# A change to a kernel

A Trainium2 kernel in raw Bass. Each change is traced through the code before it is run; then its result is given, and at the end why.

## The inputs

From the reference program:

~~~python
D_MODEL = 1024
BATCH = 1
SEQ = 2048
DEPTH = 1
DEC_BATCH = 8
DEC_SEQ = 16
PAST_LEN = 512
CHUNK = 64
D_MIX = 2 * D_MODEL
D_SSM = D_MIX // 2
SSD_HEAD_DIM = 64
N_SSD_HEADS = D_SSM // SSD_HEAD_DIM
N_SSD_GROUPS = 2
D_STATE = 128
CONV_W = 4
CONV_DIM = D_SSM + 2 * N_SSD_GROUPS * D_STATE
D_ATT = D_MIX - D_SSM
ATT_HEAD_DIM = 128
N_ATT_HEADS = D_ATT // ATT_HEAD_DIM
N_KV_HEADS = 2
IDX_HEADS = 8
IDX_DIM = 64
TOPK_MAX = 256
Q_BLOCK = 128
ALPHA = (2.0 * DEPTH) ** 0.25
BETA = (8.0 * DEPTH) ** -0.25
LN_EPS = 1e-5
RMS_EPS = 1e-5
SPLITS = (D_SSM,
          CONV_DIM,
          N_SSD_HEADS,
          N_ATT_HEADS * ATT_HEAD_DIM,
          N_KV_HEADS * ATT_HEAD_DIM,
          N_KV_HEADS * ATT_HEAD_DIM,
          D_ATT,
          IDX_HEADS * IDX_DIM,
          IDX_DIM,
          IDX_HEADS)
D_IN = sum(SPLITS)
kernel_name = 'hybrid_ssd_dsa_streaming_step'
F32 = jnp.float32
_drawn_inputs = setup_inputs
def setup_inputs(seed: int = 0) -> dict:
    key = jax.random.key(seed)
    ks = jax.random.split(key, 18)
    nrm = jax.random.normal
    dt0 = jnp.exp(jax.random.uniform(ks[9], (N_SSD_HEADS,), minval=math.log(1e-3), maxval=math.log(1e-1)))
    return {
        'x_prompt': nrm(ks[0], (BATCH, SEQ, D_MODEL), F32),
        'x_sample': nrm(ks[1], (DEC_BATCH, DEC_SEQ, D_MODEL), F32),
        'cache_k': nrm(ks[2], (DEC_BATCH, PAST_LEN, N_KV_HEADS, ATT_HEAD_DIM), F32),
        'cache_v': nrm(ks[3], (DEC_BATCH, PAST_LEN, N_KV_HEADS, ATT_HEAD_DIM), F32),
        'cache_kidx': nrm(ks[4], (DEC_BATCH, PAST_LEN, IDX_DIM), F32),
        'state_ssm': 0.1 * nrm(ks[5], (DEC_BATCH, N_SSD_HEADS, SSD_HEAD_DIM, D_STATE), F32),
        'state_conv': nrm(ks[6], (DEC_BATCH, CONV_W - 1, CONV_DIM), F32),
        'w_in': nrm(ks[7], (D_MODEL, D_IN), F32) * D_MODEL ** -0.5,
        'conv_w': nrm(ks[8], (CONV_W, CONV_DIM), F32) * CONV_W ** -0.5,
        'conv_b': 0.01 * nrm(ks[10], (CONV_DIM,), F32),
        'dt_bias': dt0 + jnp.log(-jnp.expm1(-dt0)),
        'a_log': jnp.log(jax.random.uniform(ks[11], (N_SSD_HEADS,), minval=1.0, maxval=16.0)),
        'd_skip': 1.0 + 0.1 * nrm(ks[12], (N_SSD_HEADS,), F32),
        'ssd_norm_w': 1.0 + 0.1 * nrm(ks[13], (D_SSM,), F32),
        'w_out': nrm(ks[14], (D_MIX, D_MODEL), F32) * (D_MIX ** -0.5) * BETA,
        'ln_g': 1.0 + 0.1 * nrm(ks[15], (D_MODEL,), F32),
        'ln_b': 0.01 * nrm(ks[16], (D_MODEL,), F32),
    }
def setup_inputs(seed=0):
    import zlib
    import numpy as np
    out = dict(_drawn_inputs(seed))
    spreads = {}
    factors = {'conv_b': 3.419, 'd_skip': 2.823, 'ln_b': 5.74}
    for name, (base, spread) in spreads.items():
        noise = np.random.default_rng([zlib.crc32(name.encode()), seed]).standard_normal(out[name].shape)
        drawn = base * np.exp(spread * noise) if base else spread * noise
        out[name] = __import__('jax').numpy.asarray(drawn.astype(out[name].dtype))
    for name, factor in factors.items():
        out[name] = (out[name] * factor).astype(out[name].dtype)
    return out
~~~

## The kernel

This version passes the check below. Parts that the changes do not touch are left out, as marked.

~~~python
from contextlib import ExitStack
import numpy as np
import concourse.bass as bass
from concourse import mybir
from concourse.alu_op_type import AluOpType as ALU
F32 = mybir.dt.float32
BF16 = mybir.dt.bfloat16
I32 = mybir.dt.int32
F32R = mybir.dt.float32r
ACT = mybir.ActivationFunctionType
P = 128
D = 1024
SEQ = 2048
# ... lines 14 to 16 left out
H, HP, NS = 16, 64, 128
DS = H * HP
CONVC = DS + 4 * NS
AH, HD, KVG = 8, 128, 2
IH, ID = 8, 64
TOPK = 256
TOPK_S = (PAST + NT) // 4
LS = PAST + NT
# ... lines 25 to 28 left out
KT = D // P
TILES = SEQ // P
ST = TILES
TOK = SEQ + P
C_ZS, C_XBC, C_DT, C_Q, C_K, C_V, C_ZA, C_QI, C_KI, C_WI = (
    0, 1024, 2560, 2576, 3600, 3856, 4112, 5136, 5648, 5712)
D_IN = 5720
CUTS = [(c, min(512, TOK - c)) for c in range(0, TOK, 512)]
PARTS = [(0, 0), (1, 0), (0, 1)]
SEL0 = TOPK // P
SEL = [ST] + list(range(SEL0, TILES))
def keys_of(t):
    return LS if t == ST else P * (t + 1)
SOFF = {}
# ... lines 43 to 55 left out
CONV_ROWS = NB * 3 + 4 + 1
# ... lines 57 to 73 left out
def wait(eng, sem, value):
    if value > 0:
        eng.wait_ge(sem, value)
SBUF_END = 229344
class Build:
    def __init__(self, nc, ins, outs):
# ... lines 80 to 89 left out
        self.v_p, self.v_s = (a.rearrange("b s g d -> (b s) (g d)") for a in (self.v_p, self.v_s))
        self.ki_p, self.ki_s = self.ki_p.rearrange("b s d -> (b s) d"), self.ki_s.rearrange("b s d -> (b s) d")
        self.featT = nc.dram_tensor("featT", [22, P, TOK], F32).ap()
        self.gate_s = nc.dram_tensor("gate_s", [TOK, DS], F32).ap()
        self.gate_a = nc.dram_tensor("gate_a", [TOK, DS], F32).ap()
        self.x_conv = nc.dram_tensor("x_conv", [DS // P, P, TOK], F32).ap()
        self.y_ssd = nc.dram_tensor("y_ssd", [TOK, DS], F32).ap()
        self.x_parts = nc.dram_tensor("x_parts", [2, P, KT, TOK], F32).ap()
        self.y_att = nc.dram_tensor("y_att", [TOK, DS], F32).ap()
    def mask(self, t):
        m = self.S[:, 0:(SALL + 1) // 2].bitcast(BF16)
        return m[:, SOFF[t]:SOFF[t] + keys_of(t)]
    def map(self, stage, offset):
        nc, at = self.nc, [offset]
        def place(name, shape, dt=F32):
            n = int(np.prod(shape[1:])) * (2 if dt in (BF16, mybir.dt.int16) else 4)
            t = nc.alloc_sbuf_tensor_at(f"{stage}_{name}", shape, dt, offset=self.base + at[0])
            at[0] += -(-n // 32) * 32
            assert self.base + at[0] <= SBUF_END, (stage, name, at[0])
            place.end = at[0]
            return t
        return place
    def x_tile(self, t):
        return self.x_s if t == ST else self.x_p[t * P:(t + 1) * P, :]
    def w_cols(self, c, n):
        return self.w_rows[:, :, c:c + n]
def semaphores(nc, ctx):
    def sem(name):
        s = ctx.enter_context(nc.semaphore(name))
        ctx.callback(nc.gpsimd.sem_clear, s)
        return s
    return sem
def stage_index_proj(nc, b):
    with ExitStack() as ctx:
        sem = semaphores(nc, ctx)
# ... lines 125 to 147 stand in the diff
                sp.dma_start(b.ident[:, :], b.ins["c_ident"]).then_inc(c_in, 16)
                def load(t):
                    wait(sp, x_turned, t - 2)
# ... lines 151 to 159 stand in the diff
            def _(pool):
                def store_keys(j):
                    n = len(tiles_of[j])
                    pool.wait_ge(ki_out, j + 1)
                    if j == NC - 1:
                        pool.dma_start(b.ki_s, kst[:, j % 2, 0, :]).then_inc(ki_st[j % 2], 16)
                    else:
                        pool.dma_start(b.ki_p[j * 512:(j + 1) * 512, :].rearrange("(n p) d -> p n d", p=P),
# ... lines 168 to 210 stand in the diff
                        if n >= 3:
                            fq = n - 3 - (n - 3) // 5
                            if (n - 3) % 5 < 4:
                                pe.wait_ge(q_hi, 2 * (fq + 1))
                                pe.wait_ge(q_lo, 2 * (fq + 1))
# ... lines 216 to 243 stand in the diff
                        if f < 4:
                            for r in range(2):
# ... lines 246 to 259 stand in the diff
                    n = len(tiles_of[j])
# ... lines 261 to 290 stand in the diff
                dve.wait_ge(dw_out, NC + 1)
def stage_scores(nc, b):
    with ExitStack() as ctx:
        sem = semaphores(nc, ctx)
        PS, S = b.PS, b.S
        m = b.map("scores", b.par_end)
        relu = m("relu", [P, 4, 512])
        kiS = m("kiS", [P, 2, NB, LS], F32R)
        qpad = m("qpad", [P, 2, NB, P], F32R)
        kc = S[:, SALL - 2048:SALL].rearrange("p (n c) -> p n c", c=ID)
        rows = relu[0:CONV_ROWS, 0:3, :].rearrange("p n c -> p (n c)")
        rows_in, par_turned, par_out = sem("rows_in"), sem("par_turned"), sem("par_out")
        kc_in, kc_turned, kc_hi, kc_lo = sem("kc_in"), sem("kc_turned"), sem("kc_hi"), sem("kc_lo")
        pad_zero, pad_done, new_done = sem("pad_zero"), sem("pad_done"), sem("new_done")
        sim_ready, relu_done, acc_done = sem("sim_ready"), sem("relu_done"), sem("acc_done")
        items = [(t, c, w) for t in SEL for c, w in even_pieces(keys_of(t))]
        n_s = IH * len(even_pieces(LS))
        units = [(item, h, len(items[i:i + 2])) for i in range(0, len(items), 2)
                 for h in range(IH) for item in items[i:i + 2]]
        with nc.Block() as block:
            @block.sync
            def _(sp):
                sp.dma_start(kc, b.cache_kidx.rearrange("b (k p) d -> p (b k) d", p=P)).then_inc(kc_in, 16)
                sp.dma_start(rows[0:NB * 3, :], b.ins["state_conv"].rearrange("b j c -> (b j) c")
                             ).then_inc(rows_in, 16)
                sp.dma_start(rows[NB * 3:NB * 3 + 4, :], b.ins["conv_w"]).then_inc(rows_in, 16)
                sp.dma_start(rows[NB * 3 + 4:, :], b.ins["conv_b"].unsqueeze(0)).then_inc(rows_in, 16)
            @block.tensor
            def _(pe):
                pe.wait_ge(kc_in, 16)
                for s in range(NB):
                    wait(pe, kc_lo, s - 1)
                    for i in range(4):
                        last = nc.tensor.transpose(PS[0:ID, s % 2, i * P:(i + 1) * P], kc[:, 4 * s + i, :],
                                                   b.ident[:, :])
                    last.then_inc(kc_turned, 1)
                pe.wait_ge(rows_in, 48)
                for f in range(CONVC // P):
                    last = nc.tensor.transpose(PS[:, 7, f * CONV_ROWS:(f + 1) * CONV_ROWS],
                                               rows[:, f * P:(f + 1) * P], b.ident[0:CONV_ROWS, 0:CONV_ROWS])
# ... lines 331 to 334 left out
                for n, ((t, c0, w), h, _) in enumerate(units):
                    wait(pe, relu_done, n - 7)
                    out = PS[:, n % 8, 0:w]
                    if t == ST:
                        pe.wait_ge(pad_done, n + 1)
                        for s in range(NB):
                            for part in range(2):
                                last = nc.tensor.matmul(out, qpad[:, n % 2, s, :], kiS[:, part, s, c0:c0 + w],
                                                        start=(s == 0 and part == 0),
                                                        stop=(s == NB - 1 and part == 1))
                    else:
                        for part in range(2):
                            last = nc.tensor.matmul(out, b.qs[:, h, t * P:(t + 1) * P], b.ks[:, part, c0:c0 + w],
                                                    start=(part == 0), stop=(part == 1))
                    last.then_inc(sim_ready, 1)
            @block.scalar
            def _(act):
                for s in range(NB):
                    act.wait_ge(kc_turned, s + 1)
                    for r in range(2):
                        last = nc.scalar.copy(kiS[r * ID:(r + 1) * ID, 0, s, 0:PAST], PS[0:ID, s % 2, :])
# ... lines 356 to 359 left out
                for n, ((t, c0, w), h, _) in enumerate(units):
                    act.wait_ge(sim_ready, n + 1)
                    wait(act, acc_done, n - 3)
                    nc.scalar.activation(relu[:, n % 4, 0:w], PS[:, n % 8, 0:w], ACT.Relu, scale=ID ** -0.5
                                         ).then_inc(relu_done, 1)
            @block.vector
            def _(dve):
                v = nc.vector
                for part in range(2):
                    v.tensor_copy(kiS[:, part, :, PAST:LS], b.ks[:, part, SEQ:TOK].rearrange("p (b t) -> p b t", b=NB)
                                  ).then_inc(new_done, 1)
                for s in range(NB):
                    dve.wait_ge(kc_hi, s + 1)
                    for r in range(2):
                        last = v.tensor_tensor(kiS[r * ID:(r + 1) * ID, 1, s, 0:PAST], PS[0:ID, s % 2, :],
                                               kiS[0:ID, 0, s, 0:PAST], ALU.subtract)
                    last.then_inc(kc_lo, 1)
                for n, ((t, c0, w), h, turns) in enumerate(units):
# ... lines 378 to 387 left out
                for t in range(SEL0, TILES):
                    end = SOFF[t] + keys_of(t)
                    v.memset(S[0:CHUNK, end - CHUNK:end], FLOOR)
            @block.gpsimd
            def _(pool):
                nc.gpsimd.memset(qpad[:].bitcast(F32), 0.0).then_inc(pad_zero, 1)
                pool.wait_ge(pad_zero, 1)
                for n in range(n_s):
                    if n >= 2:
                        pool.wait_ge(sim_ready, n - 1)
                    for s in range(NB):
                        last = nc.gpsimd.tensor_copy(qpad[:, n % 2, s, s * NT:(s + 1) * NT],
                                                     b.qs[:, units[n][1], SEQ + s * NT:SEQ + (s + 1) * NT])
                    last.then_inc(pad_done, 1)
def stage_project(nc, b):
    with ExitStack() as ctx:
        sem = semaphores(nc, ctx)
        PS, S = b.PS, b.S
        m = b.map("project", b.work)
        HALF = [(0, 9), (9, TILES + 1)]
        HW = 9 * P
        xp = [m("xh3", [P, KT, HW], F32R), m("xl3", [P, KT, HW], F32R)]
        raw = m("raw3", [P, 2, 4, 2 * P])
        wp = [m("wh3", [P, 2, KT, 2 * P], F32R), m("wl3", [P, 2, KT, 2 * P], F32R)]
# ... lines 412 to 426 left out
        raw_in = [sem("raw_in0"), sem("raw_in1")]
        w_hi, w_lo = sem("w_hi"), sem("w_lo")
        x_in = [sem(f"x_in{i}") for i in range(3)]
        proj, proj_out = sem("proj"), sem("proj_out")
        st_out = [nc.alloc_semaphore(name=f"st_out{i}") for i in range(4)]
# ... lines 432 to 440 left out
        cols = fcols + tcols
# ... lines 442 to 462 left out
        with nc.Block() as block:
            @block.sync
            def _(sp):
                def load_x(hf, cuts):
                    t0, t1 = HALF[hf]
                    for k, (c0, w) in enumerate(even_pieces((t1 - t0) * P)):
                        if k not in cuts:
                            continue
                        if hf:
                            sp.wait_ge(proj, used[NBLK // 2 - 2] + (c0 + w) // P)
                        for i in range(2):
                            sp.dma_start(xp[i][:, :, c0:c0 + w].bitcast(F32),
                                         b.x_parts[i, :, :, t0 * P + c0:t0 * P + c0 + w]).then_inc(x_in[k], 16)
# ... lines 476 to 484 left out
                for dst, src in ((dtb, "dt_bias"), (aneg, "a_log")):
                    sp.dma_start(dst[:, :], b.ins[src].partition_broadcast(P)).then_inc(dt_in, 16)
                for blk in range(NBLK):
# ... lines 488 to 502 left out
                    for kh in range(2):
                        wait(sp, w_lo, 2 * blk + kh - 1)
                        sp.dma_start(raw[:, kh], b.w_rows[:, 4 * kh:4 * kh + 4, cols[blk % len(cols)]:
                                                          cols[blk % len(cols)] + 2 * P]).then_inc(raw_in[kh], 16)
# ... lines 507 to 511 left out
            def _(pe):
                r = 0
                for blk in range(NBLK):
                    hf, n = blk // len(cols), blk % len(cols)
                    pe.wait_ge(w_hi, 2 * blk + 2)
                    pe.wait_ge(w_lo, 2 * blk + 2)
                    while r < used[blk]:
                        _, _, kind, i, c0, w = outs[r]
                        wait(pe, proj_out, r - 7)
                        if n == 0 and i == 0:
                            k = r - (used[blk - 1] if blk else 0)
                            pe.wait_ge(x_in[k], 32 * (hf + 1))
# ... lines 524 to 533 left out
                        last.then_inc(proj, 1)
                        r += 1
            @block.scalar
            def _(act):
                def high(blk):
                    if blk < NBLK:
                        if blk >= 2:
                            act.wait_ge(proj, used[blk - 2])
                        for kh in range(2):
                            act.wait_ge(raw_in[kh], 16 * (blk + 1))
                            nc.scalar.copy(wp[0][:, blk % 2, 4 * kh:4 * kh + 4, :], raw[:, kh]).then_inc(w_hi, 1)
# ... lines 545 to 547 left out
                for blk in range(NBLK):
# ... lines 549 to 557 left out
                    while r < used[blk]:
                        _, n, kind, i, c0, w = outs[r]
                        act.wait_ge(proj, r + 1)
                        wait(act, st_out[r % 4], 16 * (r // 4))
                        dst, src = st[:, r % 4, 0:w], PS[:, r % 8, 0:w]
# ... lines 563 to 570 left out
            def _(pool):
                def low(blk):
                    if blk < NBLK:
                        for kh in range(2):
                            pool.wait_ge(w_hi, 2 * blk + kh + 1)
                            nc.gpsimd.tensor_tensor(wp[1][:, blk % 2, 4 * kh:4 * kh + 4, :], raw[:, kh],
                                                    wp[0][:, blk % 2, 4 * kh:4 * kh + 4, :], ALU.subtract
                                                    ).then_inc(w_lo, 1)
# ... lines 579 to 590 left out
            def _(dve):
# ... lines 592 to 638 left out
                v.tensor_tensor(room[:, :], want[:, :], above[:, :], ALU.subtract).then_inc(sel, 1)
# ... lines 640 to 666 left out
                v.tensor_tensor(dt, dt, dtb[:, :].unsqueeze(1).to_broadcast([P, NTL, H]), ALU.add).then_inc(pre_v, 1)
# ... lines 668 to 687 left out
def stage_conv(nc, b):
    with ExitStack() as ctx:
        sem = semaphores(nc, ctx)
        sb = b.map("conv", b.free)
        PS = b.PS
# ... lines 693 to 700 left out
        tok_in, x_in = [sem("tok_in0"), sem("tok_in1")], [sem(f"x_in{i}") for i in range(3)]
# ... lines 702 to 705 left out
        with nc.Block() as block:
            @block.sync
            def _(sp):
# ... lines 709 to 713 left out
                def load_x(f):
                    wait(sp, turned, 5 * (f - 2))
                    sp.dma_start(x[:, f % 3, :], b.x_conv[f]).then_inc(x_in[f % 3], 16)
# ... lines 717 to 725 left out
                for i in range(NF // 4):
                    sp.wait_ge(l_out, i + 1)
                    cols = slice(512 * i, 512 * (i + 1))
                    sp.dma_start(b.conv_p.rearrange("b j c -> (b j) c")[:, cols], ends[i][0:3, :]).then_inc(l_st, 16)
                    sp.dma_start(b.conv_s.rearrange("b j c -> (b j) c")[:, cols], ends[i][3:27, :]).then_inc(l_st, 16)
# ... lines 731 to 748 left out
            def _(act):
                def rows_out(f):
                    for j, (t0, n) in enumerate(GRP):
                        act.wait_ge(turned, 5 * f + j + 1)
                        nc.scalar.copy(b.xtok[:, t0:t0 + n, f * P:(f + 1) * P],
                                       PS[:, 1 + j, 0:n * P].rearrange("p (n c) -> p n c", c=P)).then_inc(turned_out, 1)
# ... lines 755 to 757 left out
                for f in range(XF):
                    act.wait_ge(x_in[f % 3], 16 * (f // 3 + 1))
# ... lines 760 to 779 left out
def stage_ssd(nc, b):
    with ExitStack() as ctx:
        sem = semaphores(nc, ctx)
        sb = b.map("ssd", b.free)
        PS = b.PS
# ... lines 785 to 807 left out
        c_in, sn_in = sem("c_in"), sem("sn_in")
# ... lines 809 to 826 left out
        with nc.Block() as block:
            @block.sync
            def _(sp):
                for dst, src in ((upto, "c_upto"), (all_, "c_all"), (later, "c_later"), (seq, "c_seq")):
                    sp.dma_start(dst[:], b.ins[src]).then_inc(c_in, 16)
                sp.dma_start(dsk[:, :], b.ins["d_skip"].partition_broadcast(P)).then_inc(c_in, 16)
# ... lines 833 to 857 left out
            def _(pe):
                mm = nc.tensor.matmul
                pe.wait_ge(c_in, 16 * 5)
                def head(t):
                    v, cols = int(t == ST), slice(t * P, (t + 1) * P)
# ... lines 863 to 885 left out
                for t in range(NTL):
                    cols = slice(t * P, (t + 1) * P)
# ... lines 888 to 1008 left out
            def _(dve):
                v = nc.vector
                dve.wait_ge(c_in, 16 * 5)
                v.memset(b.eps[:, :], EPS)
                v.memset(St[:, :], 0.0).then_inc(s_new, 1)
                def cums(t):
                    dve.wait_ge(head_ready, t + 1)
                    wait(dve, ex_ready, t - 2)
                    v.tensor_copy(e3[:, t % 3, H:3 * H], PS[:, 6, 0:2 * H]).then_inc(cum_in, 1)
# ... lines 1018 to 1041 left out
                for t in range(NTL):
# ... lines 1043 to 1055 left out
                    v.tensor_tensor(heads(y[:, :]), heads(PS[:, 4:6, :].rearrange("p a c -> p (a c)")),
                                    bc(ex[:, t % 3, H:2 * H], HP), ALU.mult).then_inc(yo_used, 1)
# ... lines 1058 to 1085 left out
            def _(pool):
                gp = nc.gpsimd
                pool.wait_ge(c_in, 16 * 5)
# ... lines 1089 to 1129 left out
def stage_attend(nc, b):
    with ExitStack() as ctx:
        sem = semaphores(nc, ctx)
        PS = b.PS
# ... lines 1134 to 1150 left out
        c_in, c_zero, c_cast = sem("c_in"), sem("c_zero"), sem("c_cast")
        kv_in, kv_hi, kv_lo = [sem(f"kv_in{j}") for j in range(TILES // 4)], sem("kv_hi"), sem("kv_lo")
        q_in, q_hi, q_lo = sem("q_in"), sem("q_hi"), sem("q_lo")
# ... lines 1154 to 1204 left out
        with nc.Block() as block:
            @block.sync
            def _(sp):
# ... lines 1208 to 1216 left out
                sp.dma_start(lg[0:3, 4, 0:SEQ], b.ins["c_pos"]).then_inc(c_in, 16)
                sp.dma_start(lg[0:3, 5, 0:AH * P], b.ins["c_slope"][:, 0].rearrange("r h c -> r (h c)")
                             ).then_inc(c_in, 16)
                sp.dma_start(lg[:, 5, AH * P:2 * AH * P], b.ins["c_near"].rearrange("p h c -> p (h c)")
                             ).then_inc(c_in, 16)
                def load_q(n):
                    t, g = n // KVG, n % KVG
                    wait(sp, q_lo, n)
                    sp.dma_start(qraw[:], b.featT[12 + GH * g:12 + GH * (g + 1), :, t * P:(t + 1) * P].rearrange(
                        "h p c -> p h c")).then_inc(q_in, 16)
                def rows(a, n):
                    t, g = n // KVG, n % KVG
                    return a[t * P:(t + 1) * P, g * GH * HD:(g + 1) * GH * HD]
                def load_gate(n):
                    wait(sp, att_ready, n - 1)
                    sp.dma_start(za[:, n % 2, :], rows(b.gate_a, n)).then_inc(za_in[n % 2], 16)
# ... lines 1233 to 1240 left out
                for n in range(NU):
# ... lines 1242 to 1244 left out
                    sp.dma_start(rows(b.y_att, n), att[:, n % 2, :]).then_inc(att_st[n % 2], 16)
# ... lines 1246 to 1250 left out
            def _(pool):
                def parts(n):
# ... lines 1253 to 1255 left out
                    nc.gpsimd.tensor_copy(qp[0][:, n % 2], qraw[:]).then_inc(q_hi, 1)
                    pool.wait_ge(q_hi, n + 1)
                    nc.gpsimd.tensor_tensor(qp[1][:, n % 2], qraw[:], qp[0][:, n % 2], ALU.subtract
                                            ).then_inc(q_lo, 1)
# ... lines 1260 to 1269 left out
            def _(pe):
                mm = nc.tensor.matmul
                pe.wait_ge(c_cast, 4)
                def piece(hc, i):
# ... lines 1274 to 1278 left out
                    if j == 0 and i == 0:
                        pe.wait_ge(q_lo, n + 1)
# ... lines 1281 to 1284 left out
                    for e, (d0, dw) in enumerate(pieces(w, 512)):
# ... lines 1286 to 1289 left out
                        end = k0 + dw == keys_of(t)
# ... lines 1291 to 1322 left out
            def _(act):
                cp = nc.scalar.copy
                def keys_values(j):
                    act.wait_ge(kv_in[j], 64)
                    for g in range(KVG):
                        cp(kp[0][:, g, 512 * j:512 * (j + 1)], lg[:, g, 512 * j:512 * (j + 1)]).then_inc(kv_hi, 1)
                    for i in range(2):
                        t = 4 * j + 2 * i
                        cp(vp[0][:, t:t + 2, :], v_raw(j, i)).then_inc(kv_hi, 1)
# ... lines 1332 to 1341 left out
                def block(n, kb):
# ... lines 1343 to 1345 left out
                    cp(pt[0][:, c % 3].rearrange("p h c -> p (h c)"), PS[:, PT_BANK[c % 3], :]).then_inc(pt_hi, 1)
                def out(n):
                    act.wait_ge(o_ready, n + 1)
                    wait(act, b_ready, n)
                    cp(oT[:, :], PS[:, 6, :]).then_inc(o_out, 1)
                schedule(piece, exps, block, nothing, out, nothing)
            @block.vector
            def _(dve):
# ... lines 1354 to 1361 left out
                dve.wait_ge(c_in, 48)
# ... lines 1363 to 1365 left out
                v.tensor_copy(identb[:, :], b.ident[:, :]).then_inc(c_cast, 1)
                dve.wait_ge(c_cast, 4)
                def keys_values(j):
                    for g in range(KVG):
                        cols = slice(512 * j, 512 * (j + 1))
# ... lines 1371 to 1398 left out
                def block(n, kb):
                    c = block0[n] + kb
                    dve.wait_ge(pt_hi, c + 1)
                    v.tensor_tensor(pt[1][:, c % 3].rearrange("p h c -> p (h c)"), PS[:, PT_BANK[c % 3], :],
                                    pt[0][:, c % 3].rearrange("p h c -> p (h c)"), ALU.subtract).then_inc(pt_lo, 1)
# ... lines 1404 to 1414 left out
def stage_attend_sample(nc, b):
    with ExitStack() as ctx:
        sem = semaphores(nc, ctx)
        sb = b.map("sample", b.masks_end)
        PS = b.PS
# ... lines 1420 to 1438 left out
        c_in, c_zero, c_cast = sem("c_in"), sem("c_zero"), sem("c_cast")
        kT_in, q_in, za_in = sem("kT_in"), sem("q_in"), sem("za_in")
        kin_in, v_in = [sem("kin_in0"), sem("kin_in1")], [sem("v_in0"), sem("v_in1")]
        qz, q_hi, q_lo = sem("qz"), sem("q_hi"), sem("q_lo")
        new_hi, new_lo = sem("new_hi"), sem("new_lo")
        k_turned, k_hi, k_lo = sem("k_turned"), sem("k_hi"), sem("k_lo")
# ... lines 1445 to 1450 left out
        NR = (TILES + 2) // 2
# ... lines 1452 to 1454 left out
        with nc.Block() as block:
            @block.sync
            def _(sp):
# ... lines 1458 to 1471 left out
                sp.dma_start(q[:], b.featT[12:20, :, SEQ:TOK].rearrange("h p c -> p h c")).then_inc(q_in, 16)
                shift = SEQ - P - PAST
                sp.dma_start(tab[0:3, 0:LS], b.ins["c_pos"][:, shift:shift + LS]).then_inc(c_in, 16)
                sp.dma_start(tab[0:3, LS:LS + P].rearrange("r (h c) -> r h c", c=NT), b.ins["c_slope"][:, 1, :, 0:NT]
                             ).then_inc(c_in, 16)
                sp.dma_start(tab[:, LS + P:], b.ins["c_near_s"]).then_inc(c_in, 16)
# ... lines 1478 to 1499 left out
                for i in range(2):
                    sp.wait_ge(kr_st[i], 16 * len(range(i, NR, 2)))
                sp.wait_ge(att_st, 16 * AH)
            @block.tensor
            def _(pe):
                mm = nc.tensor.matmul
                def turn_keys(s):
                    pe.wait_ge(kin_in[s % 2], 16 * (s // 2 + 1))
                    for g in range(KVG):
                        wait(pe, k_lo, KVG * (s - 1) + g + 1)
# ... lines 1510 to 1513 left out
                def logits(s):
                    pe.wait_ge(k_lo, KVG * (s + 1))
                    wait(pe, p_ready, s)
                    for i, (c0, w) in enumerate(cuts):
# ... lines 1518 to 1523 left out
                        end = c0 + w == LS
# ... lines 1525 to 1545 left out
                def rows(j):
# ... lines 1547 to 1554 left out
                pe.wait_ge(q_lo, KVG)
# ... lines 1556 to 1567 left out
            def _(act):
                cp = nc.scalar.copy
                def keys_high(s):
                    for g in range(KVG):
                        act.wait_ge(k_turned, KVG * s + g + 1)
                        cp(kp[0][:, g, s, 0:PAST], PS[:, g, :]).then_inc(k_hi, 1)
                def values_high(s):
                    act.wait_ge(v_in[s % 2], 32 * (s // 2 + 1))
                    wait(act, o_ready, s - 1)
                    cp(vp[0][:, s % 2], vraw[:, s % 2]).then_inc(v_hi, 1)
                def row_out(j):
# ... lines 1579 to 1581 left out
                    cp(krow[:, j % 2, 0:w], PS[:, 7, 0:w]).then_inc(kr_out, 1)
# ... lines 1583 to 1588 left out
                for s in range(NB):
# ... lines 1590 to 1597 left out
                    cp(pt[0][:, :], PS[:, 4:6, :].rearrange("p a c -> p (a c)")[:, 0:LP]).then_inc(pt_hi, 1)
# ... lines 1599 to 1602 left out
            def _(dve):
# ... lines 1604 to 1608 left out
                v.tensor_copy(identb[:, :], b.ident[:, :]).then_inc(c_cast, 1)
# ... lines 1610 to 1612 left out
                dve.wait_ge(c_in, 48)
# ... lines 1614 to 1617 left out
                def keys_low(s):
                    for g in range(KVG):
                        dve.wait_ge(k_hi, KVG * s + g + 1)
                        v.tensor_tensor(kp[1][:, g, s, 0:PAST], PS[:, g, :], kp[0][:, g, s, 0:PAST], ALU.subtract
                                        ).then_inc(k_lo, 1)
# ... lines 1623 to 1627 left out
                for g in range(KVG):
                    dve.wait_ge(new_hi, g + 1)
                    v.tensor_tensor(kp[1][:, g, :, PAST:LS], kT[:, g, SEQ:].rearrange("p (b t) -> p b t", b=NB),
                                    kp[0][:, g, :, PAST:LS], ALU.subtract).then_inc(new_lo, 1)
                values_low(0)
                for s in range(NB):
# ... lines 1634 to 1643 left out
                    v.tensor_tensor(pt[1][:, :], PS[:, 4:6, :].rearrange("p a c -> p (a c)")[:, 0:LP], pt[0][:, :],
                                    ALU.subtract).then_inc(pt_lo, 1)
# ... lines 1646 to 1659 left out
            def _(pool):
# ... lines 1661 to 1664 left out
                def part(x, g):
# ... lines 1666 to 1668 left out
                for g in range(KVG):
                    nc.gpsimd.tensor_copy(part(0, g), group(g)).then_inc(q_hi, 1)
# ... lines 1671 to 1673 left out
def stage_out(nc, b):
    with ExitStack() as ctx:
        sem = semaphores(nc, ctx)
        m = b.map("out", b.dw_at)
        PS = b.PS
        NTL = TILES + 1
        NK = 2 * DS // P
        wp = [m("wh", [P, NK, D], F32R), m("wl", [P, NK, D], F32R)]
# ... lines 1682 to 1690 left out
        c_in = sem("c_in")
        w_in = [sem("w_in0"), sem("w_in1")]
        w_hi, w_lo = sem("w_hi"), sem("w_lo")
        mix_in, x_in = [sem(f"mix_in{i}") for i in range(3)], [sem(f"x_in{i}") for i in range(3)]
        nw_turned, nw_out = sem("nw_turned"), sem("nw_out")
        turned, m_hi, m_lo = sem("turned"), sem("m_hi"), sem("m_lo")
        proj, hsum, ln, rstd_ready, y_ready = sem("proj"), sem("hsum"), sem("ln"), sem("rstd_ready"), sem("y_ready")
# ... lines 1698 to 1701 left out
        with nc.Block() as block:
            @block.sync
            def _(sp):
# ... lines 1705 to 1708 left out
                def load(t):
                    rows = slice(t * P, (t + 1) * P)
# ... lines 1711 to 1722 left out
                for t in range(NTL):
# ... lines 1724 to 1726 left out
                    dst = b.y_s if t == ST else b.y_p[t * P:(t + 1) * P, :]
# ... lines 1728 to 1731 left out
            def _(pe):
# ... lines 1733 to 1736 left out
                def turn(t):
                    pe.wait_ge(mix_in[t % 3], 32 * (t // 3 + 1))
                    for j in range(4):
                        wait(pe, m_lo, 4 * (t - 1) + j + 1)
                        for i in range(4):
                            k = 4 * j + i
                            last = nc.tensor.transpose(PS[:, j, i * P:(i + 1) * P], mix[:, t % 3, k * P:(k + 1) * P],
                                                       b.ident[:, :])
                        last.then_inc(turned, 1)
# ... lines 1746 to 1802 left out
            def _(dve):
# ... lines 1804 to 1825 left out
                for t in range(NTL):
# ... lines 1827 to 1830 left out
                    for d in range(2):
                        dve.wait_ge(proj, 2 * t + d + 1)
                        cols = slice(d * 512, (d + 1) * 512)
# ... lines 1834 to 1851 left out
        b.PS = ctx.enter_context(nc.psum_tensor("PS", [P, 8, 512], F32))
        keep = b.map("all", 0)
        b.ident = keep("ident", [P, P])
# ... lines 1855 to 1860 left out
        b.S = keep("S", [P, SALL])
# ... lines 1862 to 1869 left out
        b.qs = m("qs", [P, IH, TOK], F32R)
        b.ks = m("ks", [P, 2, TOK], F32R)
# ... lines 1872 to 1922 left out
~~~

## The check

Each version is built for the chip and then run in the instruction-level simulator with its race detector on. The run must end, and the outputs must be finite and agree with the reference within bounds. A version can fail by a data race, a semaphore race, a deadlock, NaN or inf, wrong values, a read of memory that it has not written, or a refusal by the build. The simulator fills memory that was never written with NaN and refuses most reads of bytes that still belong to an earlier tile.

## Change 1, to the kernel above

~~~diff
--- before.py
+++ after.py
@@ -125,23 +125,26 @@
         PS = b.PS
         NW = 4 * P + ID + H + IH
         m = b.map("index_proj", b.after_q)
-        raw = m("raw", [P, KT, NW])
         wp = [m("wh", [P, KT, NW], F32R), m("wl", [P, KT, NW], F32R)]
         xin = m("xin", [P, 3, D])
-        xp = [m("xh", [P, KT, 512], F32R), m("xl", [P, KT, 512], F32R)]
-        kdw = m("kdw", [P, TOK])
+        kdw = m("kdw", [P, 2, 512])
         kst = m("kst", [P, 2, 4, ID])
+        first = m.end
+        xp = [[m(f"x{part}{i}", [P, KT, 512], F32R) for part in "hl"] for i in range(2)]
+        raw = b.map("index_raw", first + 2 * KT * 512 * 4)("raw", [P, KT, NW])
         NR = ID + H + IH
-        c_in, raw_in, w_hi, w_lo = sem("c_in"), sem("raw_in"), sem("w_hi"), sem("w_lo")
+        c_in, raw_in, w_hi, w_lo = sem("c_in"), [sem("raw_in0"), sem("raw_in1")], sem("w_hi"), sem("w_lo")
         x_in = [sem(f"x_in{i}") for i in range(3)]
         x_turned, x_hi, x_lo = sem("x_turned"), sem("x_hi"), sem("x_lo")
-        x_st = nc.alloc_semaphore(name="x_st")
+        x_st = [nc.alloc_semaphore(name=f"x_st{i}") for i in range(2)]
         proj, q_hi, q_lo = sem("proj"), sem("q_hi"), sem("q_lo")
         k_raw, k_hi, k_lo = sem("k_raw"), sem("k_hi"), sem("k_lo")
         rows_turned, ki_out, dw_out = sem("rows_turned"), sem("ki_out"), sem("dw_out")
         ki_st = [nc.alloc_semaphore(name=f"ki_st{i}") for i in range(2)]
-        tiles_of = [range(c0 // P, (c0 + w) // P) for c0, w in CUTS]
+        tiles_of = [list(range(c0 // P, (c0 + w) // P)) for c0, w in CUTS]
         NC = len(CUTS)
+        def beside(c, f):
+            return tiles_of[c + 1][f:f + 1] if c + 1 < NC and f < 4 else []
         with nc.Block() as block:
             @block.sync
             def _(sp):
@@ -151,9 +154,11 @@
                     sp.dma_start(xin[:, t % 3, :], b.x_tile(t)).then_inc(x_in[t % 3], 16)
                 for t in range(3):
                     load(t)
-                for dst, c, n in ((0, C_QI, 4 * P), (4 * P, C_KI, ID), (4 * P + ID, C_DT, H),
-                                  (4 * P + ID + H, C_WI, IH)):
-                    sp.dma_start(raw[:, :, dst:dst + n], b.w_cols(c, n)).then_inc(raw_in, 16)
+                for half in range(2):
+                    ks = slice(4 * half, 4 * half + 4)
+                    for dst, c, n in ((0, C_QI, 4 * P), (4 * P, C_KI, ID), (4 * P + ID, C_DT, H),
+                                      (4 * P + ID + H, C_WI, IH)):
+                        sp.dma_start(raw[:, ks, dst:dst + n], b.w_cols(c, n)[:, ks, :]).then_inc(raw_in[half], 16)
                 for t in range(3, TILES + 1):
                     load(t)
             @block.gpsimd
@@ -168,43 +173,44 @@
                                        kst[:, j % 2, 0:n, :]).then_inc(ki_st[j % 2], 16)
                 for c, (c0, w) in enumerate(CUTS):
                     pool.wait_ge(x_hi, tiles_of[c][-1] + 1)
-                    pool.dma_start(b.x_parts[0, :, :, c0:c0 + w], xp[0][:, :, 0:w].bitcast(F32)).then_inc(x_st, 16)
+                    pool.dma_start(b.x_parts[0, :, :, c0:c0 + w], xp[c % 2][0][:, :, 0:w].bitcast(F32)
+                                   ).then_inc(x_st[c % 2], 16)
                     pool.wait_ge(x_lo, tiles_of[c][-1] + 1)
-                    pool.dma_start(b.x_parts[1, :, :, c0:c0 + w], xp[1][:, :, 0:w].bitcast(F32)).then_inc(x_st, 16)
+                    pool.dma_start(b.x_parts[1, :, :, c0:c0 + w], xp[c % 2][1][:, :, 0:w].bitcast(F32)
+                                   ).then_inc(x_st[c % 2], 16)
                     if c:
                         store_keys(c - 1)
                 store_keys(NC - 1)
-                pool.wait_ge(x_st, 32 * NC)
+                for i in range(2):
+                    pool.wait_ge(x_st[i], 32 * len(range(i, NC, 2)))
                 pool.wait_ge(ki_st[0], 48)
                 pool.wait_ge(ki_st[1], 32)
             @block.tensor
             def _(pe):
                 mm = nc.tensor.matmul
                 pe.wait_ge(c_in, 16)
+                def turn(t):
+                    s = t % 2
+                    pe.wait_ge(x_in[t % 3], 16 * (t // 3 + 1))
+                    wait(pe, x_hi, t - 1)
+                    wait(pe, x_lo, t - 1)
+                    for k in range(KT):
+                        last = nc.tensor.transpose(PS[:, 2 * s + k // 4, (k % 4) * P:(k % 4 + 1) * P],
+                                                   xin[:, t % 3, k * P:(k + 1) * P], b.ident[:, :])
+                    last.then_inc(x_turned, 1)
                 def rows_back(j):
                     pe.wait_ge(k_raw, j + 1)
                     wait(pe, ki_out, j)
                     wait(pe, dw_out, j)
                     for i, t in enumerate(tiles_of[j]):
-                        last = nc.tensor.transpose(PS[:, 7, i * NR:(i + 1) * NR], kdw[0:NR, t * P:(t + 1) * P],
+                        last = nc.tensor.transpose(PS[:, 7, i * NR:(i + 1) * NR], kdw[0:NR, j % 2, i * P:(i + 1) * P],
                                                    b.ident[0:NR, 0:NR])
                     last.then_inc(rows_turned, 1)
+                for t in tiles_of[0]:
+                    turn(t)
                 for c, (c0, w) in enumerate(CUTS):
-                    for i, t in enumerate(tiles_of[c]):
-                        s = t % 2
-                        pe.wait_ge(x_in[t % 3], 16 * (t // 3 + 1))
-                        wait(pe, x_hi, t - 1)
-                        wait(pe, x_lo, t - 1)
-                        for k in range(KT):
-                            last = nc.tensor.transpose(PS[:, 2 * s + k // 4, (k % 4) * P:(k % 4 + 1) * P],
-                                                       xin[:, t % 3, k * P:(k + 1) * P], b.ident[:, :])
-                        last.then_inc(x_turned, 1)
-                    if c:
-                        rows_back(c - 1)
                     pe.wait_ge(x_lo, tiles_of[c][-1] + 1)
                     pe.wait_ge(x_hi, tiles_of[c][-1] + 1)
-                    pe.wait_ge(w_hi, 1)
-                    pe.wait_ge(w_lo, 1)
                     for f in range(5):
                         n = 5 * c + f
                         mcols = P if f < 4 else NR
@@ -216,28 +222,40 @@
                             else:
                                 pe.wait_ge(k_raw, (n - 3) // 5 + 1)
                         for k in range(KT):
+                            if n == 0 and k % 4 == 0:
+                                pe.wait_ge(w_hi, k // 4 + 1)
+                                pe.wait_ge(w_lo, k // 4 + 1)
                             for i, (wi_, xi) in enumerate(PARTS):
                                 last = mm(PS[0:mcols, 4 + n % 3, 0:w], wp[wi_][:, k, f * P:f * P + mcols],
-                                          xp[xi][:, k, 0:w], start=(k == 0 and i == 0), stop=(k == KT - 1 and i == 2))
+                                          xp[c % 2][xi][:, k, 0:w], start=(k == 0 and i == 0),
+                                          stop=(k == KT - 1 and i == 2))
                         last.then_inc(proj, 1)
+                        for t in beside(c, f):
+                            turn(t)
+                        if c and f == 1:
+                            rows_back(c - 1)
                 rows_back(NC - 1)
             @block.scalar
             def _(act):
                 cp = nc.scalar.copy
                 def x_high(t):
+                    c = t // 4
                     act.wait_ge(x_turned, t + 1)
-                    if t % 4 == 0 and t:
-                        act.wait_ge(proj, 5 * (t // 4))
-                        act.wait_ge(x_st, 32 * (t // 4))
+                    if t % 4 == 0 and c == 1:
+                        act.wait_ge(w_lo, 2)
+                    if t % 4 == 0 and c >= 2:
+                        act.wait_ge(proj, 5 * (c - 1))
+                        act.wait_ge(x_st[c % 2], 32 * (c // 2))
                     for j in range(2):
-                        last = cp(xp[0][:, 4 * j:4 * j + 4, (t % 4) * P:(t % 4 + 1) * P],
+                        last = cp(xp[c % 2][0][:, 4 * j:4 * j + 4, (t % 4) * P:(t % 4 + 1) * P],
                                   PS[:, 2 * (t % 2) + j, :].rearrange("p (k c) -> p k c", c=P))
                     last.then_inc(x_hi, 1)
-                act.wait_ge(raw_in, 64)
-                cp(wp[0][:], raw[:]).then_inc(w_hi, 1)
+                for t in tiles_of[0]:
+                    x_high(t)
+                for half in range(2):
+                    act.wait_ge(raw_in[half], 64)
+                    cp(wp[0][:, 4 * half:4 * half + 4, :], raw[:, 4 * half:4 * half + 4, :]).then_inc(w_hi, 1)
                 for c, (c0, w) in enumerate(CUTS):
-                    for t in tiles_of[c]:
-                        x_high(t)
                     for f in range(5):
                         n = 5 * c + f
                         act.wait_ge(proj, n + 1)
@@ -246,14 +264,27 @@
                                 rows = slice(r * ID, (r + 1) * ID)
                                 cp(b.qs[rows, 2 * f + r, c0:c0 + w], PS[rows, 4 + n % 3, 0:w]).then_inc(q_hi, 1)
                         else:
-                            cp(kdw[0:NR, c0:c0 + w], PS[0:NR, 4 + n % 3, 0:w]).then_inc(k_raw, 1)
+                            wait(act, rows_turned, c - 1)
+                            wait(act, k_lo, c - 1)
+                            cp(kdw[0:NR, c % 2, 0:w], PS[0:NR, 4 + n % 3, 0:w]).then_inc(k_raw, 1)
                             act.wait_ge(k_raw, c + 1)
                             for r in range(2):
-                                last = cp(b.ks[r * ID:(r + 1) * ID, 0, c0:c0 + w], kdw[0:ID, c0:c0 + w])
+                                last = cp(b.ks[r * ID:(r + 1) * ID, 0, c0:c0 + w], kdw[0:ID, c % 2, 0:w])
                             last.then_inc(k_hi, 1)
+                        for t in beside(c, f):
+                            x_high(t)
             @block.vector
             def _(dve):
                 v = nc.vector
+                def x_low(t):
+                    dve.wait_ge(x_hi, t + 1)
+                    cols = slice((t % 4) * P, (t % 4 + 1) * P)
+                    hi, lo = xp[t // 4 % 2]
+                    for j in range(2):
+                        last = v.tensor_tensor(lo[:, 4 * j:4 * j + 4, cols],
+                                               PS[:, 2 * (t % 2) + j, :].rearrange("p (k c) -> p k c", c=P),
+                                               hi[:, 4 * j:4 * j + 4, cols], ALU.subtract)
+                    last.then_inc(x_lo, 1)
                 def rows_out(j):
                     dve.wait_ge(rows_turned, j + 1)
                     wait(dve, ki_st[j % 2], 16 * (j // 2))
@@ -261,30 +292,30 @@
                     src = PS[:, 7, 0:n * NR].rearrange("p (n c) -> p n c", c=NR)
                     v.tensor_copy(kst[:, j % 2, 0:n, :], src[:, :, 0:ID]).then_inc(ki_out, 1)
                     v.tensor_copy(b.dw[:, tiles_of[j][0]:tiles_of[j][-1] + 1, :], src[:, :, ID:NR]).then_inc(dw_out, 1)
-                dve.wait_ge(w_hi, 1)
-                v.tensor_tensor(wp[1][:], raw[:], wp[0][:], ALU.subtract).then_inc(w_lo, 1)
+                for t in tiles_of[0]:
+                    x_low(t)
+                for half in range(2):
+                    ks = slice(4 * half, 4 * half + 4)
+                    dve.wait_ge(w_hi, half + 1)
+                    v.tensor_tensor(wp[1][:, ks, :], raw[:, ks, :], wp[0][:, ks, :], ALU.subtract).then_inc(w_lo, 1)
                 for c, (c0, w) in enumerate(CUTS):
-                    for t in tiles_of[c]:
-                        dve.wait_ge(x_hi, t + 1)
-                        cols = slice((t % 4) * P, (t % 4 + 1) * P)
-                        for j in range(2):
-                            last = v.tensor_tensor(xp[1][:, 4 * j:4 * j + 4, cols],
-                                                   PS[:, 2 * (t % 2) + j, :].rearrange("p (k c) -> p k c", c=P),
-                                                   xp[0][:, 4 * j:4 * j + 4, cols], ALU.subtract)
-                        last.then_inc(x_lo, 1)
-                    if c:
-                        rows_out(c - 1)
-                    for f in range(4):
-                        for r in range(2):
-                            rows, other = slice(r * ID, (r + 1) * ID), slice((1 - r) * ID, (2 - r) * ID)
-                            dve.wait_ge(q_hi, 2 * (4 * c + f) + r + 1)
-                            v.tensor_tensor(b.qs[other, 2 * f + r, c0:c0 + w], PS[rows, 4 + (5 * c + f) % 3, 0:w],
-                                            b.qs[rows, 2 * f + r, c0:c0 + w], ALU.subtract).then_inc(q_lo, 1)
-                    dve.wait_ge(k_hi, c + 1)
-                    for r in range(2):
-                        last = v.tensor_tensor(b.ks[r * ID:(r + 1) * ID, 1, c0:c0 + w], kdw[0:ID, c0:c0 + w],
-                                               b.ks[0:ID, 0, c0:c0 + w], ALU.subtract)
-                    last.then_inc(k_lo, 1)
+                    for f in range(5):
+                        if f < 4:
+                            for r in range(2):
+                                rows, other = slice(r * ID, (r + 1) * ID), slice((1 - r) * ID, (2 - r) * ID)
+                                dve.wait_ge(q_hi, 2 * (4 * c + f) + r + 1)
+                                v.tensor_tensor(b.qs[other, 2 * f + r, c0:c0 + w], PS[rows, 4 + (5 * c + f) % 3, 0:w],
+                                                b.qs[rows, 2 * f + r, c0:c0 + w], ALU.subtract).then_inc(q_lo, 1)
+                        else:
+                            dve.wait_ge(k_hi, c + 1)
+                            for r in range(2):
+                                last = v.tensor_tensor(b.ks[r * ID:(r + 1) * ID, 1, c0:c0 + w], kdw[0:ID, c % 2, 0:w],
+                                                       b.ks[0:ID, 0, c0:c0 + w], ALU.subtract)
+                            last.then_inc(k_lo, 1)
+                        for t in beside(c, f):
+                            x_low(t)
+                        if c and f == 1:
+                            rows_out(c - 1)
                 rows_out(NC - 1)
                 dve.wait_ge(dw_out, NC)
                 v.tensor_scalar(b.wi[:, :, :], b.dw[:, :, H:], IH ** -0.5, None, ALU.mult).then_inc(dw_out, 1)
~~~

### Trace

1. The diff in order.
- Allocation: `raw` leaves the main map and is placed by `b.map("index_raw", first + 2 * KT * 512 * 4)`. `kdw` becomes `[P, 2, 512]`, and `xp` becomes two pairs.
- Semaphores: `raw_in` and `x_st` become pairs. `tiles_of` becomes lists, and `beside(c, f)` is new.
- Sync: the weight loads are split into two K halves.
- Pool: the `x_parts` stores read `xp[c % 2]` and signal `x_st[c % 2]`, and the final waits are split.
- Tensor: `turn(t)` for chunk 0 runs first. Later turns follow matmul group f, `rows_back(c - 1)` moves after f = 1, and the weight waits move inside n = 0.
- Scalar: `x_high` gets new gates, the weights are copied in halves, and `kdw` writes get two waits.
- Vector: `x_low` becomes a function, `w_lo` goes in halves, and `rows_out` moves after f = 1.

2. Placement. One `xp` part takes 8*512*4 = 16384 bytes. From `first`, xh0 is at 0, xl0 at 16384, xh1 at 32768 and xl1 at 49152, ending at 65536. NW is 512+64+16+8 = 600, so `raw` takes 19200 bytes from 32768 to 51968. It covers all of xh1 and 2816 bytes of xl1, and touches neither xh0 nor xl0. `place.end` is set after `kst`, so `first` is defined and includes the starting offset, as `map` expects.

3. Space. The new total is 38400 + 12288 + 4096 + 2048 + 65536 = 122368 bytes. The old one was 19200 + 38400 + 12288 + 32768 + 8704 + 2048 = 113408, so growth is 8960. The value of `b.after_q` is left out, so neither the limit nor the region behind it can be summed. The assertion in `place` covers only the limit. This stays a residual risk.

4. Who may overwrite `raw`? The first writer is `x_high(4)`, with c = 1, which executes `act.wait_ge(w_lo, 2)`. `w_lo` reaches 2 only after both Vector subtractions, each behind its `w_hi`, so both readers of `raw` are finished. Vector writes xl1 in `x_low(4)` after `x_hi` 5, hence after the same gate. The loads into `raw` finished before `raw_in[half]` reached 64 (four transfers of 16), which Scalar awaits. The overlay is ordered.

5. Weight halves. Each transfer takes `[:, ks, :]` of a `[P, KT, n]` view, four K rows on both sides. PE at n = 0 waits for `w_hi` and `w_lo` at 1 before k = 0, and at 2 before k = 4. Half 0 holds k 0..3 and half 1 holds k 4..7, so every read is covered. Later groups follow on the same queue. Waits inside an open accumulation group write nothing to its bank.

6. Chunks. TOK is 2176, so NC = 5 and the tile lists are 0-3, 4-7, 8-11, 12-15 and [16]. `beside(0, 0..3)` gives 4, 5, 6, 7, and `beside(3, 0)` gives [16], with empties after. `beside(4, ·)` is empty. Every tile appears exactly once on all three engines.

7. Turns. `turn(t)` writes banks 2*(t%2) and the next one, after `x_hi` and `x_lo` reach t-1, meaning tile t-2 is evacuated by both readers. Vector reads a pair only after `x_hi` t+1, so Scalar has left those banks. `xin` slot 0 is reloaded for t = 3 after `x_turned` 1. At t = 16 the input wait is `x_in[1]` at 96, the sixth load of that slot (t = 1, 4, 7, 10, 13, 16). These agree.

8. Reuse of `xp`. For t = 8, c = 2, Scalar waits for `proj` 5 and `x_st[0]` 32: all chunk 0 matmuls and both chunk 0 stores. For t = 12 it is `proj` 10 and `x_st[1]` 32. For t = 16 it is `proj` 15 and `x_st[0]` 64. `proj` 5(c-1) also implies chunk c-2's `x_lo`, so Vector's reads of the high part are over. Vector's low write follows `x_hi`, hence the same waits.

9. Could a mixture of stores meet 32 on `x_st[0]`? The Trainium skill warns that two transfers in flight on one semaphore can blur a partial count. Here 32 is the full sum of chunk 0's two stores. Chunk 2's first store waits for `x_hi` 12, which follows Scalar's wait at tile 8. Before the 64 wait at tile 16 only chunks 0 and 2 have been issued, since chunk 4 needs `x_hi` 17. The final counts are 32*3 = 96 and 32*2 = 64. No stray increment fits.

10. `kdw` slots. Scalar writes slot c%2 after `rows_turned` c-1 and `k_lo` c-1. At c = 2 that is 1 and 1, so the PE transposes and Vector's subtraction of chunk 0 are finished. At c = 4 both are 3. Scalar's own `b.ks` copies of chunk c-2 precede `k_lo` through `k_hi`. The transposes read `i * P` within the chunk, at most 512 columns. For chunk 4 only 128 columns are written and only i = 0 is read.

11. Does the new order cycle at c = 0? PE turns 0..3 while Scalar and Vector evacuate them with no weight wait, then both process the weight halves. PE issues group 0 and turn 4, and turn 4's waits of 3 are met by chunk 0. Scalar evacuates group 0 and runs `x_high(4)`. Vector subtracts group 0 and runs `x_low(4)`. Group 3 waits for q counts of 2, which come before tile 4 on both engines. Turn 7 needs `x_lo` 6, supplied after group 1. Nothing points forward.

12. Middle trip c = 2. PE waits for `x_lo` 12, supplied after c = 1, f = 3. After f = 1, PE turns tile 13, then `rows_back(1)` needs `k_raw` 2 and `ki_out` and `dw_out` 1. The first comes from Scalar at c = 1, f = 4. The others come from Vector at c = 1, f = 1. Vector's `rows_out(1)` follows `x_low(13)`, which that turn already fed. Scalar's c = 2, f = 4 needs `rows_turned` 1, long past.

13. Pool in the loop. Its order is stores of c, then `store_keys(c - 1)`, which needs `ki_out` c. Does tile 16 then wait on something behind it? It needs chunk 2's stores, behind `store_keys(0)`, whose `ki_out` 1 is produced in c = 1. Tile 12 needs chunk 1's stores, ahead of that same `store_keys(0)`. Before `rows_out(4)`, `ki_st[0]` must be 32: `store_keys(2)` comes after chunk 3's stores, which need only tile 15. No cycle forms.

14. Projection banks 4..6. Group n waits on n-3: n = 7 takes the `k_raw` branch at 1, and n = 5 takes q counts of 6. Row copies overlap only as rows 0:64 against 64:128, different quadrants, which the Trainium skill says may share a bank at once. Bank 7 is rewritten only after `ki_out` and `dw_out` reach j. Chunk 4 waits for `x_lo` 17, produced in c = 3, then the tail transposes rows and `dw_out` reaches 5 and 6.

15. Weighing. No race, stray count, unwritten read or cycle was found. The riskiest new access is Scalar's tile 4 write over `raw`, closed by `act.wait_ge(w_lo, 2)`. The open point is the 8960 bytes of growth behind an unprinted offset: a refusal or an overlap there is possible but unsupported by the printed lines. The forecast is a pass.

Verdict before the run: it passes the check (chance of passing: 87 in 100).

### Result

The version passed the check. It also gave the right result on a Trainium2 chip.

## Why change 1 passed

A near version failed with a data race:

~~~text
RaceCondition: Single-core race (core 0)
WRITE(index_proj_xl0_66) without proper synchronization with prior op WRITE(index_raw_raw_68) that updates raw_in0 to 16, but this WRITE only waited on raw_in0 >= 0. The prior op is SDMA packets on HWDGE queue of SP (qSPDynamicHW) engines 0,1,2,3,4,5,6,7,8,9,10,11,12,13,14,15 (#4 on engine 0).
Prior Instruction I-76 :  SP DMACopy out=[dt.float32@index_raw_raw_68_set:[[4800, 128], [600, 4], [1, 512]]] in=[dt.float32@in_w_in_set+5136:[[5720, 128], [732160, 4], [1, 512]]] queue=qSPDynamicHW mode=Copy oob_is_err=True cce_op=AluOpType.bypass single_packet=False ant_dge_precooked=True  update:S[raw_in0]+=16
[cut]
~~~

From that version to this one (the hunks that bear on the fault; 3 others are left out):

~~~diff
--- before.py
+++ after.py
@@ -128,10 +128,9 @@
         wp = [m("wh", [P, KT, NW], F32R), m("wl", [P, KT, NW], F32R)]
         xin = m("xin", [P, 3, D])
-        kdw = m("kdw", [P, TOK])
+        kdw = m("kdw", [P, 2, 512])
         kst = m("kst", [P, 2, 4, ID])
         first = m.end
-        xp = [[m(f"x{part}{i}", [P, KT, 512], F32R) for i in range(2)] for part in "hl"]
+        xp = [[m(f"x{part}{i}", [P, KT, 512], F32R) for part in "hl"] for i in range(2)]
         raw = b.map("index_raw", first + 2 * KT * 512 * 4)("raw", [P, KT, NW])
-        xp = [[xp[0][0], xp[1][0]], [xp[0][1], xp[1][1]]]
         NR = ID + H + IH
         c_in, raw_in, w_hi, w_lo = sem("c_in"), [sem("raw_in0"), sem("raw_in1")], sem("w_hi"), sem("w_lo")
~~~

The version holds because `raw` shares memory only with the second pair of `xp`. The comprehension `for part in "hl"] for i in range(2)` allocates xh0, xl0, xh1 and xl1, 16384 bytes each. `raw` starts 32768 bytes after `first` and takes 8 * 600 * 4 = 19200 bytes, so it covers xh1 and 2816 bytes of xl1. Chunk 0's tiles, which are split before the weights arrive, use only xh0 and xl0.

The first write over `raw` is `x_high(4)`, behind `act.wait_ge(w_lo, 2)`. That count needs both Vector subtractions, the last readers of `raw`. `x_low(4)` follows through `x_hi`.

The near version looped `for i in range(2)] for part in "hl"`, so memory held xh0, xh1, xl0, xl1. Regrouping the Python lists afterwards moved no bytes. `raw` then lay over xl0, which Vector writes in `x_low` for tiles 0 to 3 with no wait on `raw_in` or `w_lo`. The message names that pair: WRITE of `index_proj_xl0_66` against the DMA into `index_raw_raw_68`, which "only waited on raw_in0 >= 0". The rule comes from the message: a write over a DMA's destination must be ordered after that DMA's completion, shown here by its semaphore `raw_in0`. The Trainium skill's DMA page likewise lets only the full increment mean that the data has landed.

The trace in hindsight. The forecast was right. Step 2 decided it by adding up the offsets and finding that `raw` touches neither xh0 nor xl0; step 4 closed the second half with the `w_lo` gate. The near version fails exactly step 2's test. Step 3 rested on the left-out value of `b.after_q`, and said so; the passing run settles that the 8960 bytes of growth are accepted by the build and cause no failure there, and the chip run also gave the right result.

To carry over. When a buffer is laid over part of a list of buffers by a byte offset, write out the allocation order that the comprehension produces and check that every overlaid buffer's first write waits for the last reader; regrouping the list afterwards does not move the memory.
